# A change to a kernel

A Trainium2 kernel in raw Bass for eight cores. Each change is traced through the code before it is run; then its result is given, and at the end why.

## The inputs

From the reference program:

~~~python
D_MODEL = 1024
BATCH = 8
SEQ = 2048
DEPTH = 1
DEC_BATCH = 128
DEC_SEQ = 8
PAST_LEN = 16384
MIX_WIDTH = D_MODEL
SGU_WIDTH = MIX_WIDTH // 2
SGU_GROUPS = 8
SGU_GROUP_DIM = SGU_WIDTH // SGU_GROUPS
SGU_CHUNK = 128
RET_WIDTH = MIX_WIDTH - SGU_WIDTH
RET_HEADS = 4
RET_DK = RET_WIDTH // RET_HEADS
RET_DV = RET_WIDTH // RET_HEADS
RET_CHUNK = 128
ROPE_THETA = 10000.0
PLE_DIM = 256
RMS_EPS = 1e-6
LN_EPS = 1e-5
IN_WIDTH = 3 * SGU_WIDTH + RET_HEADS * (2 * RET_DK + 2 * RET_DV)
def setup_inputs(seed: int = 0) -> dict:
    key = jax.random.key(seed)
    ks = jax.random.split(key, 16)
    f32 = jnp.float32
    nrm = lambda k, shape, s: jax.random.normal(k, shape, f32) * s
    return {
        "x_prompt": nrm(ks[0], (BATCH, SEQ, D_MODEL), 1.0),
        "x_sample": nrm(ks[1], (DEC_BATCH, DEC_SEQ, D_MODEL), 1.0),
        "state_ret": nrm(ks[2], (DEPTH, DEC_BATCH, RET_HEADS, RET_DK, RET_DV), 0.5),
        "p_prompt": nrm(ks[3], (DEPTH, BATCH, SEQ, PLE_DIM), 1.0),
        "p_sample": nrm(ks[4], (DEPTH, DEC_BATCH, DEC_SEQ, PLE_DIM), 1.0),
        "w_in": nrm(ks[5], (DEPTH, D_MODEL, IN_WIDTH), D_MODEL ** -0.5),
        "w_out": nrm(ks[6], (DEPTH, MIX_WIDTH, D_MODEL), MIX_WIDTH ** -0.5),
        "norm_pre": 1.0 + nrm(ks[7], (DEPTH, D_MODEL), 0.05),
        "norm_post": 1.0 + nrm(ks[8], (DEPTH, D_MODEL), 0.05),
        "sgu_w": nrm(ks[9], (DEPTH, SGU_GROUPS, SGU_CHUNK, SGU_CHUNK), SGU_CHUNK ** -0.5),
        "sgu_b": 1.0 + nrm(ks[10], (DEPTH, SGU_GROUPS, SGU_CHUNK), 0.1),
        "sgu_ln": 1.0 + nrm(ks[11], (DEPTH, SGU_WIDTH), 0.05),
        "ret_gn": 1.0 + nrm(ks[12], (DEPTH, RET_HEADS * RET_DV), 0.05),
        "w_ple_proj": nrm(ks[13], (DEPTH, PLE_DIM, D_MODEL), PLE_DIM ** -0.5),
        "w_ple_gate": nrm(ks[14], (DEPTH, D_MODEL, D_MODEL), D_MODEL ** -0.5),
    }
~~~

## The kernel

This version passes the check below. Parts that the changes do not touch are left out, as marked.

~~~python
import numpy as np
from contextlib import ExitStack
import concourse.bass as bass
import concourse.mybir as mybir
from concourse.bass_utils import run_bass_kernel_spmd
F32 = mybir.dt.float32
BF16 = mybir.dt.bfloat16
ALU = mybir.AluOpType
AF = mybir.ActivationFunctionType
NCORES = 8
D = 1024
SEQ = 2048
# ... lines 13 to 19 left out
NSLOT = 4
# ... lines 21 to 74 left out
PLAIN_NAMES = [("wout", k) for k in range(4, 8)] + [("wple", k) for k in range(2)] + ["wsTs", "x4"]
# ... lines 76 to 85 left out
def build_program():
# ... lines 87 to 103 left out
    wsT_d = din("wsT", [128, 8, 128])
    wsTs_d = din("wsTs", [128, 8, 128])
# ... lines 106 to 113 left out
    with st:
# ... lines 115 to 126 left out
        dd = sb("dd", [128, 4, 128])
# ... lines 128 to 132 left out
        identb = sb("identb", [128, 128], BF16)
        wsT = sb("wsTb", [128, 8, 128], BF16)
        wsTs = sb("wsTsb", [128, 8, 128], BF16)
        mhalf = sb("mhalf", [128, 4])
        X = [sb("x%d" % i, [128, D]) for i in range(NSLOT)]
        A = [sb("xt%d" % i, [128, 8, 128], BF16) for i in range(NSLOT)]
        QK = [sb("qk%d" % i, [128, 8, 128], BF16) for i in range(NSLOT)]
        VX = [sb("vx%d" % i, [128, 512], BF16) for i in range(NSLOT)]
        KRB = [sb("kr%d" % i, [128, 512], BF16) for i in range(NSLOT)]
        SUB = [sb("su%d" % i, [128, 512]) for i in range(NSLOT)]
        PT = [sb("pt%d" % i, [128, 2, 128], BF16) for i in range(NSLOT)]
        RP = [sb("rope%d" % i, [128, 256]) for i in range(NSLOT)]
        QR = [sb("qr%d" % i, [128, 512], BF16) for i in range(NSLOT)]
        VB = [sb("vb%d" % i, [128, 512], BF16) for i in range(2)]
        VH = [sb("vh%d" % i, [128, 512], BF16) for i in range(2)]
        SC = [sb("sc%d" % i, [128, 4, 128], BF16) for i in range(2)]
        TMP = [sb("tmp%d" % i, [128, 512]) for i in range(6)]
        BA = [sb("ba%d" % i, [128, 1024]) for i in range(2)]
        Sst = sb("Sst", [128, 4, 128])
        Sbf = [sb("Sbf%d" % i, [128, 4, 128], BF16) for i in range(2)]
        stat = [sb("stat%d" % i, [128, 64]) for i in range(NSLOT)]
        ZZ = psum("z", [128, 1024])
# ... lines 155 to 166 stand in the diff
        d_y = [st.enter_context(nc.semaphore("d_y%d" % i)) for i in range(NSLOT)]
        d_st = [st.enter_context(nc.semaphore("d_st%d" % i)) for i in range(5)]
        d_wo = [st.enter_context(nc.semaphore("d_wo%d" % i)) for i in range(2)]
        d_wg = [st.enter_context(nc.semaphore("d_wg%d" % i)) for i in range(4)]
        d_sb = [st.enter_context(nc.semaphore("d_sb%d" % i)) for i in range(4)]
        d_ss = [st.enter_context(nc.semaphore("d_ss%d" % i)) for i in range(5)]
        d_c = sems("dma", "ld_ident ld_cf ld_gT ld_gln ld_gn ld_bT ld_gpost ld_p st_v st_sp st_yt0 st_yt1")
        def cfs(name):
            o, w = CF[name]
            return cf[:, o:o + w]
        def h4(ap):
            return ap.rearrange("p (h n) -> p h n", h=4)
        def flat(ap):
            return ap.rearrange("p k n -> p (k n)")
        stg = [stage[:, i * 1024:(i + 1) * 1024] for i in range(4)] + [xst[:], BA[0][:], BA[1][:]]
        stb = stage[:].bitcast(BF16)
        S0f = [stage[:, i * 512:(i + 1) * 512] for i in range(3)] + [SUB[2][:], SUB[3][:]]
        S0B_AT = [11, 12, 13, 14, 15, 2, 3, 4, 5, None, 0, 1, 6, 7, 8, 9]
        S0b = [SUB[2][:].bitcast(BF16)[:, 0:512] if j is None else stb[:, j * 512:(j + 1) * 512] for j in S0B_AT]
# ... lines 186 to 189 left out
        def sl(pos):
            return pos % NSLOT
# ... lines 192 to 194 left out
        def gb(i):
            return GG[:, i * 512:(i + 1) * 512]
        def kr_of(pos):
            return KRS if pos == SPOS else KRB[sl(pos)][:]
        def su_of(pos):
            return SUB[pos if pos < 4 else pos % 2][:]
# ... lines 201 to 224 left out
        def ms(pos):
            return sc_(pos, 1, 2)
        def rstd(pos):
            return sc_(pos, 2, 3)
        def rms(pos):
            return sc_(pos, 3, 4)
        def e2(pos):
            return sc_(pos, 4, 8)
        def gve(pos):
            return sc_(pos, 8, 12)
        def grs(pos):
# ... lines 236 to 238 left out
        def ms2(pos):
            return sc_(pos, 17, 18)
        def rstd2(pos):
            return sc_(pos, 18, 19)
        def mv(pos):
            return sc_(pos, 25, 27)
        def ve(pos):
            return sc_(pos, 27, 28)
        def rs(pos):
            return sc_(pos, 28, 29)
        def x_count(pos):
            return 16 * (pos // NSLOT + 1)
# ... lines 251 to 259 left out
        def sp_program(e):
            wd, wa = dve_s["wd"], act_s["wa"]
            def free_slot(name):
# ... lines 263 to 266 left out
                if was == "wsT":
                    e.wait_ge(dve_s["wsT"], 1)
                elif was[0] == "w":
                    e.wait_ge(wd, W_AT[was[1:]])
                    e.wait_ge(wa, W_AT[was[1:]])
                else:
                    e.wait_ge(wd if was[1] % 2 == 0 else wa, PLAIN_AT[was])
# ... lines 274 to 282 left out
            def x_load(pos):
                if pos >= NSLOT:
                    e.wait_ge(d_y[sl(pos)], x_count(pos - NSLOT))
                e.dma_start(out=X[sl(pos)][:], in_=x_d[TILE[pos]]).then_inc(d_x[sl(pos)], 16)
            def rope_load(pos):
                if pos >= NSLOT:
                    e.wait_ge(dve_s["rotk"], pos - NSLOT + 1)
                e.dma_start(out=RP[sl(pos)][:], in_=rope_d[TILE[pos]]).then_inc(d_rp[sl(pos)], 16)
            def xT_load(pos):
                if pos == 4:
                    e.wait_ge(wd, W_AT[SLOT_LIST[4][-1][1:]])
                    e.wait_ge(wa, W_AT[SLOT_LIST[4][-1][1:]])
                else:
                    e.wait_ge(pool_s["xt"], pos - 4)
                e.dma_start(out=xst[:], in_=xT_d[TILE[pos]]).then_inc(d_stg[4], 16)
            def p_load(pos):
                if pos > 0:
                    e.wait_ge(pool_s["pt"], pos)
                e.dma_start(out=pst[:], in_=pT_d[TILE[pos]]).then_inc(d_c["ld_p"], 16)
            def y_store(pos):
                e.wait_ge(dve_s["y"], pos + 1)
                dst = ys if pos == SPOS else yp[TILE[pos] * 128:(TILE[pos] + 1) * 128, :]
                e.dma_start(out=dst, in_=X[sl(pos)][:]).then_inc(d_y[sl(pos)], 16)
            def state_load(f):
# ... lines 307 to 309 left out
                if f == 19:
                    e.wait_ge(dve_s["mixa"], 4)
# ... lines 312 to 316 left out
            def state_store(b):
                i = (16 + b) % 5
                e.wait_ge(dve_s["s1"], b + 1)
                gi, h = b // 4, b % 4
                e.dma_start(out=ss_out[4 * gi:4 * gi + 4, h].rearrange("b d e -> d b e"), in_=h4(S0f[i])).then_inc(d_ss[i], 16)
            e.dma_start(out=cf[:, 0:128], in_=cf_d[:, 0:128]).then_inc(d_c["ld_ident"], 16)
            x_load(0)
            e.dma_start(out=gT[:], in_=gT_d).then_inc(d_c["ld_gT"], 16)
# ... lines 325 to 333 left out
            e.dma_start(out=cf[:, 128:CF_W], in_=cf_d[:, 128:CF_W]).then_inc(d_c["ld_cf"], 16)
# ... lines 335 to 338 left out
            e.dma_start(out=gln[:], in_=gvec_d[:, 1024:1536]).then_inc(d_c["ld_gln"], 16)
# ... lines 340 to 344 left out
            plain("wsT", wsT_d.rearrange("p g n -> p (g n)"))
            e.dma_start(out=gn[:], in_=gn_d).then_inc(d_c["ld_gn"], 16)
            e.dma_start(out=bT[:], in_=bT_d).then_inc(d_c["ld_bT"], 16)
# ... lines 348 to 356 left out
            e.dma_start(out=gpost[:], in_=gvec_d[:, 0:1024]).then_inc(d_c["ld_gpost"], 16)
# ... lines 358 to 362 left out
            plain("wsTs", wsTs_d.rearrange("p g n -> p (g n)"))
# ... lines 364 to 374 left out
            for pos in range(5, NPOS):
# ... lines 376 to 378 left out
                if pos == SPOS + 1:
                    e.wait_ge(dve_s["svn"], SPOS + 2)
                    e.dma_start(out=v_out, in_=tsv(SPOS)[:]).then_inc(d_c["st_v"], 16)
# ... lines 382 to 401 left out
            e.wait_ge(dve_s["S"], prompt_tiles(NCH))
            e.dma_start(out=sp_out.rearrange("h d e -> d h e"), in_=Sst[:]).then_inc(d_c["st_sp"], 16)
            y_store(NCH - 1)
            dst = yp[TILE[NCH] * 128:(TILE[NCH] + 1) * 128, :]
            for m in range(2):
                e.wait_ge(dve_s["ty"], m + 1)
                e.dma_start(out=dst[:, m * 512:(m + 1) * 512], in_=X[sl(NCH)][:, m * 512:(m + 1) * 512]).then_inc(d_c["st_yt%d" % m], 16)
            for i in range(NSLOT):
                e.wait_ge(d_y[i], 16 * len([p for p in range(NCH) if sl(p) == i]))
            for i in range(5):
                e.wait_ge(d_ss[i], 16 * len([b for b in range(16) if (16 + b) % 5 == i]))
            e.wait_ge(d_c["st_v"], 16)
            e.wait_ge(d_c["st_sp"], 16)
            e.wait_ge(d_c["st_yt0"], 16)
            e.wait_ge(d_c["st_yt1"], 16)
        def pe_program(e):
            wd, wa = dve_s["wd"], act_s["wa"]
            z_done = {nb: pe_s[Z_DONE[nb]] for nb in Z_DONE}
            z_free = {SU: act_s["su"], SV: act_s["sv"], SG: act_s["sg"], ZQ: dve_s["rotq"], ZK: dve_s["rotk"],
# ... lines 421 to 435 stand in the diff
                    if pos < 4:
                        e.wait_ge(dve_s["xtd"], pos + 1)
                        e.wait_ge(act_s["xta"], pos + 1)
                    else:
                        e.wait_ge(pool_s["xt"], pos - 3)
                i = Z_AT[pos, nb]
                if i >= 2:
                    p2, n2 = Z_ORDER[i - 2]
                    e.wait_ge(z_free[n2], p2 + 1)
                for k in range(8):
                    if pos == 0 and k % 2 == 0:
                        e.wait_ge(wd, W_AT[nb, k // 2])
                        e.wait_ge(wa, W_AT[nb, k // 2])
                    m = e.matmul(out=zb(pos, nb), lhsT=A[sl(pos)][:, k, :], rhs=win[:, k, nb * 512:(nb + 1) * 512], start=(k == 0), stop=(k == 7))
                m.then_inc(z_done[nb], 1)
            def qktr(pos):
                if pos >= 1:
                    e.wait_ge(pool_s["qr"], pos + 1)
                else:
                    e.wait_ge(dve_s["ident"], 1)
                    e.wait_ge(pool_s["qr"], 1)
                e.wait_ge(pool_s["kr"], pos + 1)
                for h in range(4):
                    e.transpose(out=PTv[:, h, :], in_=qr_of(pos)[:, h * 128:(h + 1) * 128], identity=identb[:])
                for h in range(4):
                    m = e.transpose(out=PTv[:, 4 + h, :], in_=kr_of(pos)[:, h * 128:(h + 1) * 128], identity=identb[:])
                m.then_inc(pe_s["qkt"], 1)
            def scores(pos):
# ... lines 464 to 467 left out
                m.then_inc(pe_s["sc"], 1)
            def uu(pos):
                e.wait_ge(pool_s["vh"], pos + 1)
                g = h4(gb(3))
                kr = KRB[sl(pos)]
                for h in range(4):
                    m = e.matmul(out=g[:, h, :], lhsT=kr[:, h * 128:(h + 1) * 128], rhs=VH[pos % 2][:, h * 128:(h + 1) * 128], start=True, stop=True)
                m.then_inc(pe_s["u"], 1)
            def oo(pos):
                t = TILE[pos]
                e.wait_ge(dve_s["sc"], pos + 1)
# ... lines 479 to 486 left out
            def sgu(pos):
                e.wait_ge(pool_s["vx7"], 1) if pos == SPOS else e.wait_ge(dve_s["vx"], pos + 1 if pos < SPOS else pos)
                if pos == 0:
                    e.wait_ge(dve_s["wsT"], 1)
                if pos == SPOS:
                    e.wait_ge(dve_s["wsTs"], 1)
                ps = gb(2)
                ws = wsTs if pos == SPOS else wsT
# ... lines 495 to 497 left out
            def mixtr(pos):
                e.wait_ge(dve_s["mixa"], pos + 1)
                e.wait_ge(pool_s["mixb"], pos + 1)
                for h in range(4):
                    e.transpose(out=PTv[:, h, :], in_=VX[sl(pos)][:, h * 128:(h + 1) * 128], identity=identb[:])
                for h in range(4):
                    m = e.transpose(out=PTv[:, 4 + h, :], in_=KRB[sl(pos)][:, h * 128:(h + 1) * 128], identity=identb[:])
                m.then_inc(pe_s["mxt"], 1)
            def out_half(pos, n):
                if n == 0:
                    e.wait_ge(act_s["mx"], pos + 1)
                for k in range(8):
                    if pos == 0 and n == 0:
                        if k >= 4:
                            e.wait_ge(wd if k % 2 == 0 else wa, PLAIN_AT["wout", k])
                        elif k % 2 == 0:
                            e.wait_ge(d_wo[k // 2], 16)
                    m = e.matmul(out=gb(og(pos) + n), lhsT=A[sl(pos)][:, k, :], rhs=wout[:, k, n * 512:(n + 1) * 512], start=(k == 0), stop=(k == 7))
                m.then_inc(pe_s["out"], 1)
            def x1tr(pos):
                e.wait_ge(dve_s["x1b"], pos + 1)
# ... lines 519 to 521 left out
            def gate(pos):
                e.wait_ge(act_s["x1"], pos + 1)
# ... lines 524 to 530 left out
            def ple(pos):
                e.wait_ge(pool_s["pt"], pos + 1)
                for n in range(2):
                    for k in range(2):
                        if pos == 0 and n == 0:
                            e.wait_ge(wd if k == 0 else wa, 31)
                        m = e.matmul(out=gb(pg(pos) + n), lhsT=PT[sl(pos)][:, k, :], rhs=wple[:, k, n * 512:(n + 1) * 512], start=(k == 0), stop=(k == 1))
                m.then_inc(pe_s["ple"], 1)
            def s_inter(b):
                if b == 0:
                    e.wait_ge(dve_s["ot"], SPOS)
# ... lines 542 to 548 left out
            def s_out():
                e.wait_ge(dve_s["sc"], SPOS + 1)
# ... lines 551 to 560 left out
            def s_upd(b):
                gi, h = b // 4, b % 4
                if b == 0:
                    e.wait_ge(dve_s["vm"], 1)
# ... lines 565 to 697 left out
            for pos in range(5, NCH):
# ... lines 699 to 708 left out
                e.wait_ge(dve_s["S"], prompt_tiles(u))
                ple(u - 1)
                fill(pos, 0, 1)
                e.wait_ge(act_s["x1"], u)
# ... lines 713 to 717 left out
                e.wait_ge(act_s["th"], u)
# ... lines 719 to 724 left out
                e.wait_ge(dve_s["th"], u)
# ... lines 726 to 728 left out
                if pos != SPOS:
                    uu(pos)
                    e.wait_ge(dve_s["ot"], u + 1)
                    if pos > SPOS:
                        e.wait_ge(dve_s["s1"], 16 - len(upd))
# ... lines 734 to 751 left out
            e.wait_ge(dve_s["mixa"], last)
            e.wait_ge(dve_s["S"], prompt_tiles(last - 1))
            ple(last - 2)
            z(last, SV)
            e.wait_ge(act_s["x1"], last - 1)
            qktr(last)
            z(last, ZV)
            e.wait_ge(dve_s["th"], last - 1)
# ... lines 760 to 763 left out
            e.wait_ge(dve_s["ot"], last)
            oo(last)
            z(last, SG)
            e.wait_ge(dve_s["sc"], last + 1)
            sgu(last)
            z(last, RG)
            e.wait_ge(act_s["th"], last - 1)
# ... lines 771 to 777 left out
            for n in range(2):
                for k in range(8):
                    m = e.matmul(out=ZZ[:, n * 512:(n + 1) * 512], lhsT=A[s][:, k, :], rhs=wout[:, k, n * 512:(n + 1) * 512], start=(k == 0), stop=(k == 7))
# ... lines 781 to 783 left out
            e.wait_ge(act_s["x1"], last)
            for k in range(8):
                e.matmul(out=gb(og(last - 1)), lhsT=A[sl(last - 1)][:, k, :], rhs=wgate[:, k, 0:512], start=(k == 0), stop=(k == 7))
            e.wait_ge(dve_s["mixa"], last + 1)
            e.wait_ge(dve_s["S"], prompt_tiles(last))
            ple(last - 1)
            e.wait_ge(dve_s["tx1b"], 1)
            for k in range(4):
                m = e.transpose(out=PTv[:, k, :], in_=QK[s][:, k, :], identity=identb[:])
            m.then_inc(pe_s["tx1"], 1)
            for k in range(8):
                m = e.matmul(out=gb(og(last - 1) + 1), lhsT=A[sl(last - 1)][:, k, :], rhs=wgate[:, k, 512:1024], start=(k == 0), stop=(k == 7))
            m.then_inc(pe_s["gate"], 1)
            e.wait_ge(dve_s["td"], 2)
            e.wait_ge(act_s["tx1a"], 1)
            for mm in range(2):
                for k in range(4):
                    e.matmul(out=ZZ[:, mm * 512:(mm + 1) * 512], lhsT=A[s][:, k, :], rhs=wgate[:, k, mm * 512:(mm + 1) * 512], start=(k == 0), stop=False)
                if mm == 0:
                    e.wait_ge(dve_s["tx1b"], 2)
                    for k in range(4, 8):
                        m = e.transpose(out=PTv[:, k, :], in_=QK[s][:, k, :], identity=identb[:])
                    m.then_inc(pe_s["tx1"], 1)
            e.wait_ge(act_s["th"], last)
            e.wait_ge(pool_s["pt"], last + 1)
# ... lines 809 to 813 left out
            for mm in range(2):
                for k in range(4, 8):
                    m = e.matmul(out=ZZ[:, mm * 512:(mm + 1) * 512], lhsT=A[s][:, k, :], rhs=wgate[:, k, mm * 512:(mm + 1) * 512], start=False, stop=(k == 7))
                m.then_inc(pe_s["tgate"], 1)
        def act_program(e):
            wa = act_s["wa"]
            def w_cast(nb, c):
                i, k = SLOT_OF["w", nb, c], 2 * c + 1
                if nb == ZQ and c == 0:
                    e.wait_ge(d_c["ld_gT"], 16)
                e.wait_ge(d_stg[i], 16 * SLOT_USE["w", nb, c])
                e.activation(out=win[:, k, nb * 512:(nb + 1) * 512], in_=stg[i][:, 512:1024], func=AF.Identity, scale=gT[:, k:k + 1]).then_inc(wa, 1)
            def plain(name, dst, scale):
                i = SLOT_OF[name]
                e.wait_ge(d_stg[i], 16 * SLOT_USE[name])
                if name[0] == "wout" and name[1] >= 4:
                    if name[1] == 5:
                        e.wait_ge(d_c["ld_gn"], 16)
                    e.activation(out=dst, in_=stg[i], func=AF.Identity, scale=gn[:, name[1] - 4:name[1] - 3]).then_inc(wa, 1)
                else:
                    e.activation(out=dst, in_=stg[i], func=AF.Copy, scale=scale).then_inc(wa, 1)
            def sq(pos):
                if pos == 4:
                    e.wait_ge(d_stg[SLOT_OF["x4"]], 16 * SLOT_USE["x4"])
                else:
                    e.wait_ge(d_x[sl(pos)], x_count(pos))
                xin = stg[SLOT_OF["x4"]] if pos == 4 else X[sl(pos)][:]
# ... lines 841 to 847 stand in the diff
                e.wait_ge(pool_s["rms"], pos + 1)
                e.wait_ge(pe_s["z_v"], pos + 1)
                e.activation(out=VB[pos % 2][:], in_=zb(pos, ZV), func=AF.Identity, scale=rms(pos)).then_inc(act_s["vb"], 1)
            def sv(pos):
                if pos == 0:
                    e.wait_ge(pool_s["rstd"], 4)
                if pos < 4:
                    e.wait_ge(pool_s["kr"], 2 if pos < 2 else 3)
                else:
                    e.wait_ge(pool_s["kr"] if pos == SPOS else pool_s["qr"], pos + 1)
                e.wait_ge(pe_s["z_sv"], pos + 1)
                e.activation(out=tsv(pos)[:], in_=zb(pos, SV), func=AF.Gelu_apprx_tanh, scale=rstd(pos)).then_inc(act_s["sv"], 1)
            def su(pos):
                e.wait_ge(pe_s["z_su"], pos + 1)
                e.activation(out=su_of(pos), in_=zb(pos, SU), func=AF.Gelu_apprx_tanh, scale=rstd(pos)).then_inc(act_s["su"], 1)
            def sg(pos):
                if pos < 4:
                    e.wait_ge(pool_s["mixb"], (2, 2, 3, 3)[pos])
                else:
                    e.wait_ge(pool_s["kr"], pos + 1)
                e.wait_ge(pe_s["z_sg"], pos + 1)
                e.activation(out=tsg(pos)[:], in_=zb(pos, SG), func=AF.Silu, scale=rstd(pos)).then_inc(act_s["sg"], 1)
            def g2(pos):
                if pos == 3:
                    e.wait_ge(pool_s["mixb"], 1)
                if pos == 4:
                    e.wait_ge(pool_s["sgm"], 4)
                if pos > 4:
                    e.wait_ge(pool_s["mixb"], pos)
                e.wait_ge(pe_s["z_rg"], pos + 1)
                e.activation(out=tg2(pos)[:], in_=zb(pos, RG), func=AF.Silu, scale=rstd(pos)).then_inc(act_s["g2"], 1)
            def qk(pos):
                e.wait_ge(pe_s["qkt"], pos + 1)
                e.activation(out=QK[sl(pos)][:], in_=PTv, func=AF.Copy).then_inc(act_s["qk"], 1)
            def sbf(pos):
                t = TILE[pos]
                e.wait_ge(dve_s["S"], prompt_tiles(pos))
                e.activation(out=Sbf[(t + 1) % 2][:], in_=Sst[:], func=AF.Copy).then_inc(act_s["sbf"], 1)
            def mx(pos):
                e.wait_ge(pe_s["mxt"], pos + 1)
                e.activation(out=A[sl(pos)][:], in_=PTv, func=AF.Copy).then_inc(act_s["mx"], 1)
            def dump(pos):
                e.wait_ge(pe_s["out"], 2 * pos + 2)
                e.activation(out=flat(A[sl(pos)][:]), in_=GG[:, og(pos) * 512:(og(pos) + 2) * 512], func=AF.Square, accum_out=ssq2(pos)).then_inc(act_s["dump"], 1)
            def x1(pos):
                e.wait_ge(pe_s["x1t"], pos + 1)
                e.activation(out=A[sl(pos)][:], in_=PTv, func=AF.Copy).then_inc(act_s["x1"], 1)
            def th(pos):
                if pos < 4:
                    e.wait_ge(dve_s["x1"], pos + 3) if pos < 2 else e.wait_ge(dve_s["y"], pos - 1)
# ... lines 898 to 900 left out
                e.activation(out=bth(pos)[:], in_=GG[:, gg(pos) * 512:(gg(pos) + 2) * 512], func=AF.Tanh, scale=0.5).then_inc(act_s["th"], 1)
            def so():
                e.wait_ge(pe_s["so"], 1)
                e.wait_ge(pool_s["mixb"], SPOS)
                e.activation(out=tot(SPOS)[:], in_=gb(4), func=AF.Copy).then_inc(act_s["so"], 1)
            sq(0)
            xta(0)
            for c in range(4):
                w_cast(ZQ, c)
            for p in range(1, 4):
                sq(p)
                xta(p)
# ... lines 913 to 973 left out
            x1(2)
            plain(("wple", 1), wple[:, 1, :], 0.5)
            th(1)
            sq(4)
            x1(3)
            th(2)
# ... lines 980 to 987 left out
            for pos in range(5, NCH):
                u = pos - 1
                th(u - 1)
# ... lines 991 to 1000 left out
                x1(u)
# ... lines 1002 to 1007 left out
            th(last - 2)
# ... lines 1009 to 1025 left out
            x1(last - 1)
            for n in range(2):
                e.wait_ge(pe_s["tx1"], n + 1)
                e.activation(out=A[s][:, 4 * n:4 * n + 4, :], in_=PTv[:, 4 * n:4 * n + 4, :], func=AF.Copy).then_inc(act_s["tx1a"], 1)
                if n == 0:
                    th(last - 1)
# ... lines 1032 to 1034 left out
        def dve_program(e):
            wd = dve_s["wd"]
            def w_cast(nb, c):
                i, k = SLOT_OF["w", nb, c], 2 * c
                if nb == ZQ and c == 0:
                    e.wait_ge(d_c["ld_gT"], 16)
                e.wait_ge(d_stg[i], 16 * SLOT_USE["w", nb, c])
                e.tensor_scalar(out=win[:, k, nb * 512:(nb + 1) * 512], in0=stg[i][:, 0:512], scalar1=gT[:, k:k + 1], scalar2=None, op0=ALU.mult).then_inc(wd, 1)
            def plain(name, dst, half=False):
                i = SLOT_OF[name]
                e.wait_ge(d_stg[i], 16 * SLOT_USE[name])
                if name[0] == "wout" and name[1] >= 4:
                    if name[1] == 4:
                        e.wait_ge(d_c["ld_gn"], 16)
                    e.tensor_scalar(out=dst, in0=stg[i], scalar1=gn[:, name[1] - 4:name[1] - 3], scalar2=None, op0=ALU.mult).then_inc(wd, 1)
                elif half:
                    e.tensor_scalar(out=dst, in0=stg[i], scalar1=0.5, scalar2=None, op0=ALU.mult).then_inc(wd, 1)
                else:
# ... lines 1053 to 1059 stand in the diff
                ra, rb = tq(pos) if nb == ZQ else tk(pos)
                z = zb(pos, nb)
                cos2 = RP[sl(pos)][:, 0:128].unsqueeze(1).to_broadcast([128, 4, 128])
                sin2 = RP[sl(pos)][:, 128:256].rearrange("p (a n) -> p a n", a=2).unsqueeze(1).to_broadcast([128, 4, 2, 64])
                if nb == ZQ:
                    e.wait_ge(d_rp[sl(pos)], x_count(pos))
                    if pos == 3:
                        e.wait_ge(pool_s["qr"], 1)
                    if pos == 4:
                        e.wait_ge(pool_s["sgm"], 4)
                    if pos > 4 and pos - 1 != SPOS:
                        e.wait_ge(dve_s["vx"], pos if pos <= SPOS else pos - 1)
                else:
                    if pos < 3:
                        e.wait_ge(pool_s["qr"], pos + 2)
                    elif pos == 3:
                        e.wait_ge(pool_s["kr"], 1)
                    elif pos == 4:
                        e.wait_ge(pool_s["mixb"], 4)
                    else:
                        e.wait_ge(pool_s["sgm"], pos)
                    if pos == SPOS + 1:
                        e.wait_ge(d_c["st_v"], 16)
                e.wait_ge(pe_s[Z_DONE[nb]], pos + 1)
                e.tensor_tensor(out=h4(ra[:]), in0=h4(z), in1=cos2, op=ALU.mult)
                e.tensor_tensor(out=rb[:].rearrange("p (h a n) -> p h a n", h=4, a=2),
                                in0=z.rearrange("p (h a n) -> p h a n", h=4, a=2)[:, :, ::-1, :], in1=sin2,
                                op=ALU.mult).then_inc(dve_s["rotq" if nb == ZQ else "rotk"], 1)
            def st6(pos):
                e.wait_ge(act_s["sv"], pos + 1)
                e.bn_stats(out=sc_(pos, 19, 25), in_=tsv(pos)[:]).then_inc(dve_s["st6"], 1)
            def mv_(pos):
                e.wait_ge(dve_s["st6"], pos + 1)
                e.bn_aggr(out=mv(pos), in_=sc_(pos, 19, 25)).then_inc(dve_s["mv"], 1)
            def svn(pos):
                t = tsv(pos)[:]
                e.wait_ge(pool_s["rs"], pos + 1)
                e.tensor_scalar(out=t, in0=t, scalar1=mv(pos)[:, 0:1], scalar2=rs(pos), op0=ALU.subtract, op1=ALU.mult).then_inc(dve_s["svn"], 1)
            def vx(pos):
                t = tsv(pos)[:]
                if pos == 0:
                    e.wait_ge(d_c["ld_gln"], 16)
                if pos == SPOS:
                    e.wait_ge(dve_s["svn"], pos + 1)
                    e.tensor_tensor(out=t, in0=t, in1=gln[:], op=ALU.mult).then_inc(dve_s["svn"], 1)
                else:
                    e.wait_ge(dve_s["svn"], pos + 1 if pos < SPOS else pos + 2)
                    e.tensor_tensor(out=VX[sl(pos)][:], in0=t, in1=gln[:], op=ALU.mult).then_inc(dve_s["vx"], 1)
            def scm(pos):
                g = h4(gb(2))
                if pos == 0:
                    e.wait_ge(pool_s["dd"], 1)
                e.wait_ge(pe_s["sc"], pos + 1)
                if pos == SPOS:
                    for h in range(4):
                        m = e.scalar_tensor_tensor(out=SC[pos % 2][:, h, :], in0=g[:, h, :], scalar=cfs("dcols")[:, h:h + 1], in1=cfs("tms"),
                                                   op0=ALU.mult, op1=ALU.mult)
                    m.then_inc(dve_s["sc"], 1)
                else:
                    e.tensor_tensor(out=SC[pos % 2][:], in0=g, in1=dd[:], op=ALU.mult).then_inc(dve_s["sc"], 1)
            def sup(pos):
# ... lines 1121 to 1123 left out
                if t > 0:
                    e.wait_ge(act_s["sbf"], t)
                    e.wait_ge(dve_s["S"], t)
                if t == 0:
                    e.tensor_copy(out=Sst[:], in_=u).then_inc(dve_s["S"], 1)
                else:
# ... lines 1130 to 1132 left out
                    m.then_inc(dve_s["S"], 1)
            def gst(pos, h):
# ... lines 1135 to 1137 left out
                if h == 3:
                    m.then_inc(dve_s["gst"], 1)
            def gmv(pos):
                e.wait_ge(dve_s["gst"], pos + 1)
                for h in range(4):
                    m = e.bn_aggr(out=sc_(pos, 53 + 2 * h, 55 + 2 * h), in_=sc_(pos, 29 + 6 * h, 35 + 6 * h))
                m.then_inc(dve_s["gmv"], 1)
            def ot(pos):
                t = tot(pos)
                if pos == 3:
                    e.wait_ge(pool_s["mixb"], 1)
                if pos == 4:
                    e.wait_ge(pool_s["sgm"], 2)
                if pos > 4:
                    e.wait_ge(pool_s["mixb"], pos)
                e.wait_ge(pool_s["grs"], pos + 1)
                for h in range(4):
                    m = e.tensor_scalar(out=t[:, h * 128:(h + 1) * 128], in0=h4(gb(ob(pos)))[:, h, :], scalar1=sc_(pos, 53 + 2 * h, 54 + 2 * h),
                                        scalar2=grs(pos)[:, h:h + 1], op0=ALU.subtract, op1=ALU.mult)
                m.then_inc(dve_s["ot"], 1)
            def sgb(pos):
                if pos == 0:
                    e.wait_ge(d_c["ld_bT"], 16)
# ... lines 1161 to 1163 left out
                e.tensor_tensor(out=g8, in0=g8, in1=bT[:, c:c + 8].unsqueeze(2).to_broadcast([128, 8, 64]), op=ALU.add).then_inc(dve_s["sgb"], 1)
            def mixa(pos):
                e.wait_ge(pool_s["sgm"], pos + 1)
                e.wait_ge(dve_s["sgb"], pos + 1)
                e.tensor_tensor(out=VX[sl(pos)][:], in0=su_of(pos), in1=gb(2), op=ALU.mult).then_inc(dve_s["mixa"], 1)
            def dmul(pos):
                g = GG[:, og(pos) * 512:(og(pos) + 2) * 512]
                if pos == 0:
                    e.wait_ge(d_c["ld_gpost"], 16)
                    e.wait_ge(act_s["wa"], 28)
                if 2 <= pos < 4:
                    e.wait_ge(dve_s["x1"], pos - 1)
                if pos >= 4:
                    e.wait_ge(dve_s["y"], 3) if pos == 4 else e.wait_ge(dve_s["x1"], pos)
                e.wait_ge(pool_s["rstd2"], pos + 1)
                e.scalar_tensor_tensor(out=bd(pos)[:], in0=g, scalar=rstd2(pos), in1=gpost[:], op0=ALU.mult, op1=ALU.mult).then_inc(dve_s["d"], 1)
            def x1(pos):
                e.wait_ge(dve_s["d"], pos + 1)
                e.tensor_tensor(out=X[sl(pos)][:], in0=X[sl(pos)][:], in1=bd(pos)[:], op=ALU.add).then_inc(dve_s["x1"], 1)
            def x1b(pos):
                e.wait_ge(dve_s["x1"], pos + 1)
                e.tensor_copy(out=flat(QK[sl(pos)][:]), in_=X[sl(pos)][:]).then_inc(dve_s["x1b"], 1)
            def thm(pos):
                e.wait_ge(act_s["th"], pos + 1)
                e.wait_ge(pe_s["ple"], pos + 1)
                e.scalar_tensor_tensor(out=bth(pos)[:], in0=bth(pos)[:], scalar=1.0, in1=GG[:, pg(pos) * 512:(pg(pos) + 2) * 512], op0=ALU.add, op1=ALU.mult).then_inc(dve_s["th"], 1)
            def yadd(pos):
                e.wait_ge(dve_s["th"], pos + 1)
                e.tensor_tensor(out=X[sl(pos)][:], in0=X[sl(pos)][:], in1=bth(pos)[:], op=ALU.add).then_inc(dve_s["y"], 1)
            def s1(b):
                i = (16 + b) % 5
                e.wait_ge(d_st[i], 16 * ((16 + b) // 5 - (2 if i else 3)))
                e.wait_ge(pe_s["su7"], b + 1)
                e.scalar_tensor_tensor(out=S0f[i], in0=S0f[i], scalar=float(GAM[b % 4] ** 8), in1=gb(4), op0=ALU.mult, op1=ALU.add).then_inc(dve_s["s1"], 1)
            def km(gi):
# ... lines 1199 to 1204 stand in the diff
            xtd(1)
            rot(0, ZQ)
            xtd(2)
            rot(1, ZQ)
            xtd(3)
            w_cast(ZK, 0)
            rot(2, ZQ)
            w_cast(ZK, 1)
            rot(3, ZQ)
            w_cast(ZK, 2)
            w_cast(ZK, 3)
            for p in range(4):
                w_cast(SV, p)
                rot(p, ZK)
            w_cast(SU, 0)
            w_cast(SU, 1)
            st6(0)
            w_cast(SU, 2)
            mv_(0)
            st6(1)
            w_cast(SU, 3)
            mv_(1)
            svn(0)
            w_cast(ZV, 0)
            vx(0)
            svn(1)
            w_cast(ZV, 1)
            vx(1)
            st6(2)
            st6(3)
# ... lines 1235 to 1237 left out
            svn(2)
            svn(3)
            scm(0)
            w_cast(ZV, 3)
            vx(2)
            vx(3)
            i1 = SLOT_OF["wsT"]
            e.wait_ge(d_stg[i1], 16 * SLOT_USE["wsT"])
            e.tensor_tensor(out=wsT[:], in0=stg[i1].rearrange("p (g n) -> p g n", g=8),
                            in1=cfs("tm").unsqueeze(1).to_broadcast([128, 8, 128]), op=ALU.mult).then_inc(dve_s["wsT"], 1)
# ... lines 1248 to 1252 left out
            for h in range(4):
                gst(0, h)
            gmv(0)
# ... lines 1256 to 1259 left out
            for h in range(4):
                gst(1, h)
            gmv(1)
            sup(2)
            ot(0)
            for c in range(2):
                w_cast(SG, c)
            for h in range(4):
                gst(2, h)
            gmv(2)
            ot(1)
            for c in range(2, 4):
                w_cast(SG, c)
            for h in range(4):
                gst(3, h)
            gmv(3)
            sup(3)
            ot(2)
            sgb(0)
            mixa(0)
            plain(("wout", 4), wout[:, 4, :])
            sgb(1)
            mixa(1)
            ot(3)
# ... lines 1284 to 1301 left out
            e.wait_ge(d_stg[i3], 16 * SLOT_USE["wsTs"])
            e.tensor_tensor(out=wsTs[:], in0=stg[i3].rearrange("p (g n) -> p g n", g=8),
                            in1=cfs("tms").unsqueeze(1).to_broadcast([128, 8, 128]), op=ALU.mult).then_inc(dve_s["wsTs"], 1)
# ... lines 1305 to 1323 left out
            for pos in range(5, NCH):
# ... lines 1325 to 1343 left out
                if pos == SPOS:
# ... lines 1345 to 1351 left out
                    e.wait_ge(pool_s["kr"], SPOS + 1)
                    for gi in range(3):
                        km(gi)
                    e.wait_ge(dve_s["km"], 3)
# ... lines 1356 to 1389 left out
            e.wait_ge(pool_s["rstd2"], last + 1)
            for n in range(2):
                c0, c1 = n * 512, (n + 1) * 512
                e.scalar_tensor_tensor(out=BA[0][:, c0:c1], in0=ZZ[:, c0:c1], scalar=rstd2(last), in1=gpost[:, c0:c1], op0=ALU.mult, op1=ALU.mult).then_inc(dve_s["td"], 1)
                e.wait_ge(dve_s["td"], n + 1)
                e.tensor_tensor(out=X[s][:, c0:c1], in0=X[s][:, c0:c1], in1=BA[0][:, c0:c1], op=ALU.add).then_inc(dve_s["tx1"], 1)
                e.wait_ge(dve_s["tx1"], n + 1)
                e.tensor_copy(out=flat(QK[s][:, 4 * n:4 * n + 4, :]), in_=X[s][:, c0:c1]).then_inc(dve_s["tx1b"], 1)
            thm(last - 1)
            yadd(last - 1)
            for m in range(2):
# ... lines 1401 to 1403 left out
                e.scalar_tensor_tensor(out=BA[0][:, c0:c1], in0=BA[0][:, c0:c1], scalar=1.0, in1=gb(m), op0=ALU.add, op1=ALU.mult).then_inc(dve_s["tg"], 1)
                e.wait_ge(dve_s["tg"], m + 1)
                e.tensor_tensor(out=X[s][:, c0:c1], in0=X[s][:, c0:c1], in1=BA[0][:, c0:c1], op=ALU.add).then_inc(dve_s["ty"], 1)
        def pool_program(e):
# ... lines 1408 to 1411 left out
            def chain(pos):
                e.wait_ge(act_s["sq"], pos + 1)
                e.tensor_scalar(out=ms(pos), in0=ssq(pos), scalar1=1.0 / D, scalar2=RMS_EPS, op0=ALU.mult, op1=ALU.add).then_inc(pool_s["ms"], 1)
                e.wait_ge(pool_s["ms"], pos + 1)
                e.tensor_tensor(out=rstd(pos), in0=ms(pos), in1=mhalf[:, 0:1], op=ALU.pow).then_inc(pool_s["rstd"], 1)
                if pos >= 4:
                    gn_eps(pos)
                e.wait_ge(pool_s["rstd"], pos + 1)
                e.tensor_tensor(out=rms(pos), in0=rstd(pos), in1=rstd(pos), op=ALU.mult).then_inc(pool_s["rms"], 1)
            def gn_eps(pos):
                if pos == 0:
                    e.wait_ge(d_c["ld_cf"], 16)
                e.tensor_scalar(out=e2(pos), in0=cfs("gepss" if pos == SPOS else "geps"), scalar1=ms(pos), scalar2=None, op0=ALU.mult).then_inc(pool_s["e2"], 1)
            def xt(pos):
                e.wait_ge(d_stg[4], 16 * (XT_USE0 + pos))
                e.wait_ge(pe_s["gate"], pos - 3)
                e.tensor_copy(out=flat(A[sl(pos)][:]), in_=xst[:]).then_inc(pool_s["xt"], 1)
            def pt(pos):
                e.wait_ge(d_c["ld_p"], 16 * (pos + 1))
                if pos >= 4:
                    e.wait_ge(pe_s["ple"], pos - 3)
                e.tensor_copy(out=flat(PT[sl(pos)][:]), in_=pst[:]).then_inc(pool_s["pt"], 1)
            def qr(pos):
                ra, rb = tq(pos)
                e.wait_ge(dve_s["rotq"], pos + 1)
                e.tensor_tensor(out=qr_of(pos), in0=ra[:], in1=rb[:], op=ALU.add).then_inc(pool_s["qr"], 1)
            def kr(pos):
                ra, rb = tk(pos)
                if pos == SPOS:
                    e.wait_ge(dve_s["wd"], 31)
                    e.wait_ge(act_s["wa"], 31)
                e.wait_ge(dve_s["rotk"], pos + 1)
                e.tensor_tensor(out=kr_of(pos), in0=ra[:], in1=rb[:], op=ALU.add).then_inc(pool_s["kr"], 1)
            def vh(pos):
                wk = cfs("wkvs" if pos == SPOS else "wkv")
                e.wait_ge(act_s["vb"], pos + 1)
                e.tensor_tensor(out=h4(VH[pos % 2][:]), in0=h4(VB[pos % 2][:]), in1=wk.unsqueeze(2).to_broadcast([128, 4, 128]), op=ALU.mult).then_inc(pool_s["vh"], 1)
            def lnr(pos):
                e.wait_ge(dve_s["mv"], pos + 1)
                e.tensor_scalar(out=ve(pos), in0=mv(pos)[:, 1:2], scalar1=LN_EPS, scalar2=None, op0=ALU.add).then_inc(pool_s["ve"], 1)
                e.wait_ge(pool_s["ve"], pos + 1)
                e.tensor_tensor(out=rs(pos), in0=ve(pos), in1=mhalf[:, 0:1], op=ALU.pow).then_inc(pool_s["rs"], 1)
            def sgm(pos):
                e.wait_ge(act_s["sg"], pos + 1)
                e.tensor_tensor(out=su_of(pos), in0=su_of(pos), in1=tsg(pos)[:], op=ALU.mult).then_inc(pool_s["sgm"], 1)
            def mixb(pos):
                e.wait_ge(act_s["g2"], pos + 1)
                e.wait_ge(dve_s["ot"], pos + 1)
                e.tensor_tensor(out=KRB[sl(pos)][:], in0=tot(pos)[:], in1=tg2(pos)[:], op=ALU.mult).then_inc(pool_s["mixb"], 1)
            def gnr(pos):
                gm = sc_(pos, 53, 61).rearrange("p (h a) -> p h a", h=4)
                e.wait_ge(pool_s["e2"], pos + 1)
                e.wait_ge(dve_s["gmv"], pos + 1)
                e.tensor_tensor(out=gve(pos), in0=gm[:, :, 1], in1=e2(pos), op=ALU.add).then_inc(pool_s["gve"], 1)
                e.wait_ge(pool_s["gve"], pos + 1)
                e.tensor_tensor(out=grs(pos), in0=gve(pos), in1=mhalf[:], op=ALU.pow).then_inc(pool_s["grs"], 1)
            def r2(pos):
                e.wait_ge(act_s["dump"], pos + 1)
                e.tensor_scalar(out=ms2(pos), in0=ssq2(pos), scalar1=1.0 / D, scalar2=RMS_EPS, op0=ALU.mult, op1=ALU.add).then_inc(pool_s["ms2"], 1)
                e.wait_ge(pool_s["ms2"], pos + 1)
                e.tensor_tensor(out=rstd2(pos), in0=ms2(pos), in1=mhalf[:, 0:1], op=ALU.pow).then_inc(pool_s["rstd2"], 1)
            def s0(b):
                if b == 0:
                    e.wait_ge(dve_s["wd"], 31)
                    e.wait_ge(act_s["wa"], 31)
                if b == 9:
                    e.wait_ge(dve_s["mixa"], 3)
                e.dma_start(out=h4(S0b[b]), in_=st_in[b].rearrange("h d e -> d h e")).then_inc(d_sb[b // 4], 16)
# ... lines 1480 to 1485 stand in the diff
            chain(3)
            e.wait_ge(d_c["ld_cf"], 16)
            for h in range(4):
                m = e.tensor_scalar(out=dd[:, h, :], in0=cfs("tm"), scalar1=cfs("dcol")[:, h:h + 1], scalar2=None, op0=ALU.mult)
            m.then_inc(pool_s["dd"], 1)
            qr(1)
            qr(2)
            gn_eps(0)
            qr(3)
            for p in range(1, 4):
                gn_eps(p)
            for p in range(4):
                kr(p)
            lnr(0)
            lnr(1)
            lnr(2)
            lnr(3)
            vh(0)
            vh(1)
            wout_load(0)
            vh(2)
            gnr(0)
            wout_load(1)
            vh(3)
            gnr(1)
            mixb(0)
            gnr(2)
            wgate_load(0)
            mixb(1)
            gnr(3)
            wgate_load(1)
            sgm(0)
            mixb(2)
            sgm(1)
            wgate_load(2)
            mixb(3)
            sgm(2)
            wgate_load(3)
            sgm(3)
            r2(0)
            r2(1)
            pt(0)
            r2(2)
            pt(1)
            r2(3)
            pt(2)
            xt(4)
            pt(3)
            qr(4)
            chain(4)
            xt(5)
            kr(4)
            vh(4)
            pt(4)
            lnr(4)
            xt(6)
            sgm(4)
            chain(5)
            gnr(4)
            pt(5)
# ... lines 1546 to 1550 left out
            for pos in range(5, NCH):
                u = pos - 1
                mixb(u)
                qr(pos)
                kr(pos)
                s0s(pos, 1)
                vh(pos)
                s0s(pos, 2)
                if pos + 2 < NPOS:
                    xt(pos + 2)
                if pos + 1 < NPOS:
                    pt(pos + 1)
# ... lines 1563 to 1567 left out
                if pos == SPOS:
                    e.wait_ge(dve_s["svn"], SPOS + 2)
                    e.tensor_copy(out=VX[sl(SPOS)][:], in_=tsv(SPOS)[:]).then_inc(pool_s["vx7"], 1)
# ... lines 1571 to 1588 left out
            e.tensor_scalar(out=sc_(q, 61, 62), in0=ssq2(q), scalar1=1.0 / D, scalar2=RMS_EPS, op0=ALU.mult, op1=ALU.add).then_inc(pool_s["tms"], 1)
            e.wait_ge(act_s["lsq"], 2)
            e.wait_ge(pool_s["tms"], 1)
            e.tensor_scalar(out=ms2(q), in0=sc_(q, 62, 63), scalar1=1.0 / D, scalar2=sc_(q, 61, 62), op0=ALU.mult, op1=ALU.add).then_inc(pool_s["ms2"], 1)
            e.wait_ge(pool_s["ms2"], q + 1)
            e.tensor_tensor(out=rstd2(q), in0=ms2(q), in1=mhalf[:, 0:1], op=ALU.pow).then_inc(pool_s["rstd2"], 1)
            e.wait_ge(act_s["tsq"], 1)
            e.tensor_scalar(out=sc_(last, 61, 62), in0=ssq2(last), scalar1=1.0 / D, scalar2=RMS_EPS, op0=ALU.mult, op1=ALU.add).then_inc(pool_s["tms"], 1)
            e.wait_ge(act_s["tsq"], 2)
            e.wait_ge(pool_s["tms"], 2)
            e.tensor_scalar(out=ms2(last), in0=sc_(last, 62, 63), scalar1=1.0 / D, scalar2=sc_(last, 61, 62), op0=ALU.mult, op1=ALU.add).then_inc(pool_s["ms2"], 1)
            e.wait_ge(pool_s["ms2"], last + 1)
            e.tensor_tensor(out=rstd2(last), in0=ms2(last), in1=mhalf[:, 0:1], op=ALU.pow).then_inc(pool_s["rstd2"], 1)
# ... lines 1602 to 1613 left out
def _prep(x_prompt, x_sample, state_ret, p_prompt, p_sample, w_in, w_out, norm_pre, norm_post,
# ... lines 1615 to 1624 left out
    wsT = np.ascontiguousarray(sgu_w.transpose(2, 0, 1))
    wsTs = np.zeros((128, 8, 128), np.float32)
# ... lines 1627 to 1656 left out
~~~

## The check

Each version is built for the chip and then run in the instruction-level simulator with its race detector on. The run must end, and the outputs must be finite and agree with the reference within bounds. A version can fail by a data race, a semaphore race, a deadlock, NaN or inf, wrong values, a read of memory that it has not written, or a refusal by the build. The simulator fills memory that was never written with NaN and refuses most reads of bytes that still belong to an earlier tile.

## Change 1, to the kernel above

~~~diff
--- before.py
+++ after.py
@@ -155,12 +155,14 @@
         TT = psum("t", [128, 512])
         GG = psum("g", [128, 2560])
         PTv = TT[:].bitcast(BF16).rearrange("p (k n) -> p k n", k=8)
+        GGb = GG[:].bitcast(BF16)
+        XB = [SUB[i][:].bitcast(BF16) for i in range(4)]
         def sems(eng, names):
             return {n: st.enter_context(nc.semaphore(eng + "_" + n)) for n in names.split()}
         pe_s = sems("pe", "xt z_su z_sv z_sg z_q z_k z_v z_rg qkt sc u o sgu mxt out x1t gate ple si so su7 tout tple tx1 tgate")
         act_s = sems("act", "sq xta wa vb sv su sg g2 qk sbf mx dump x1 th so lsq tsq tx1a tth")
-        dve_s = sems("dve", "ident xtd wd rotq rotk st6 mv svn vx sc S gst gmv ot mixa d x1 x1b th y vm km s1 sgb wsT wsTs td tx1 tx1b tg ty")
-        pool_s = sems("pool", "mhalf ms rstd rms e2 dd qr kr vh ve rs sgm mixb gve grs ms2 rstd2 pt xt vx7 tms")
+        dve_s = sems("dve", "ident xb xtd wd rotq rotk st6 mv svn vx sc S gst gmv ot mixa d x1 x1b th y vm km s1 sgb wsT wsTs td tx1 tx1b tg ty")
+        pool_s = sems("pool", "mhalf ms rstd rms e2 dd qr kr vh ve rs sgm mixb gve grs ms2 rstd2 pt xt vx7 tms xb")
         d_stg = [st.enter_context(nc.semaphore("d_stg%d" % i)) for i in range(NSTG)]
         d_x = [st.enter_context(nc.semaphore("d_x%d" % i)) for i in range(NSLOT)]
         d_rp = [st.enter_context(nc.semaphore("d_rp%d" % i)) for i in range(NSLOT)]
@@ -421,15 +423,17 @@
                       ZV: act_s["vb"], RG: act_s["g2"]}
             def xtr(pos):
                 g0 = 2 * (pos % 2)
-                gx = GG[:, g0 * 512:(g0 + 2) * 512].rearrange("p (k n) -> p k n", k=8)
-                e.wait_ge(d_x[sl(pos)], x_count(pos))
+                gx = GGb[:, g0 * 1024:(g0 + 1) * 1024].rearrange("p (k n) -> p k n", k=8)
                 if pos == 0:
-                    e.wait_ge(d_c["ld_ident"], 16)
+                    e.wait_ge(dve_s["ident"], 1)
+                    e.wait_ge(dve_s["xb"], 1)
+                else:
+                    e.wait_ge(pool_s["xb"], pos)
                 for n in range(2):
                     if pos >= 2:
                         e.wait_ge(dve_s["xtd"] if n == 0 else act_s["xta"], pos - 1)
                     for k in range(4 * n, 4 * n + 4):
-                        m = e.transpose(out=gx[:, k, :], in_=X[sl(pos)][:, k * 128:(k + 1) * 128], identity=cfs("ident"))
+                        m = e.transpose(out=gx[:, k, :], in_=XB[pos][:, k * 128:(k + 1) * 128], identity=identb[:])
                     m.then_inc(pe_s["xt"], 1)
             def z(pos, nb):
                 if nb == ZQ:
@@ -841,7 +845,7 @@
                 e.activation(out=flat(QK[sl(pos)][:]), in_=xin, func=AF.Square, accum_out=ssq(pos)).then_inc(act_s["sq"], 1)
             def xta(pos):
                 g0 = 2 * (pos % 2)
-                gx = GG[:, g0 * 512:(g0 + 2) * 512].rearrange("p (k n) -> p k n", k=8)
+                gx = GGb[:, g0 * 1024:(g0 + 1) * 1024].rearrange("p (k n) -> p k n", k=8)
                 e.wait_ge(pe_s["xt"], 2 * pos + 2)
                 e.activation(out=A[sl(pos)][:, 4:8, :], in_=gx[:, 4:8, :], func=AF.Copy).then_inc(act_s["xta"], 1)
             def vb(pos):
@@ -1053,7 +1057,7 @@
                     e.tensor_copy(out=dst, in_=stg[i]).then_inc(wd, 1)
             def xtd(pos):
                 g0 = 2 * (pos % 2)
-                gx = GG[:, g0 * 512:(g0 + 2) * 512].rearrange("p (k n) -> p k n", k=8)
+                gx = GGb[:, g0 * 1024:(g0 + 1) * 1024].rearrange("p (k n) -> p k n", k=8)
                 e.wait_ge(pe_s["xt"], 2 * pos + 1)
                 e.tensor_copy(out=A[sl(pos)][:, 0:4, :], in_=gx[:, 0:4, :]).then_inc(dve_s["xtd"], 1)
             def rot(pos, nb):
@@ -1199,6 +1203,8 @@
                 e.tensor_scalar(out=KM[gi], in0=KRS, scalar1=cfs("gm4")[:, gi:gi + 1], scalar2=None, op0=ALU.mult).then_inc(dve_s["km"], 1)
             e.wait_ge(d_c["ld_ident"], 16)
             e.tensor_copy(out=identb[:], in_=cfs("ident")).then_inc(dve_s["ident"], 1)
+            e.wait_ge(d_x[0], 16)
+            e.tensor_copy(out=XB[0], in_=X[0][:]).then_inc(dve_s["xb"], 1)
             xtd(0)
             for c in range(4):
                 w_cast(ZQ, c)
@@ -1480,6 +1486,9 @@
             e.memset(mhalf[:], -0.5).then_inc(pool_s["mhalf"], 1)
             e.wait_ge(pool_s["mhalf"], 1)
             chain(0)
+            for p in range(1, 4):
+                e.wait_ge(d_x[p], 16)
+                e.tensor_copy(out=XB[p], in_=X[p][:]).then_inc(pool_s["xb"], 1)
             chain(1)
             qr(0)
             chain(2)
~~~

### Trace

1. The hunks in order.
   - Names: `GGb` is GG viewed as bf16, [128, 5120]. `XB[i]` is SUB[i] viewed as bf16, [128, 1024]. New semaphores are dve `xb` and pool `xb`.
   - PE `xtr`: gx becomes `GGb[:, g0 * 1024:(g0 + 1) * 1024]`, the source becomes XB[pos], and the identity becomes identb. The waits on d_x and ld_ident give way to dve `ident`, dve `xb` and pool `xb`.
   - ACT `xta` and DVE `xtd`: the same new gx.
   - DVE head: d_x[0] wait, then a copy X[0] to XB[0], dve `xb` +1.
   - Pool: after chain(0), three waits on d_x[1..3] and copies to XB[1..3], pool `xb` +1 each.

2. Shapes and sizes. SUB[i] is 512 fp32, 2048 bytes, so XB has 1024 bf16 elements, equal to X's 1024 columns. `XB[pos][:, k * 128:(k + 1) * 128]` reaches 1024 at k = 7. XB has four entries; `xtr` addresses positions 0 to 3, since later positions take A from `xt` on pool. No SBUF or PSUM tensor is added, so space is unchanged.

3. Are the transposes legal? Input, identity and output are all bf16, and the Trainium skill on PSUM says that a transpose writes the input dtype uncast. Each output run is 128 elements, unit step, starting at a multiple of 256 bytes, so the pair-wise 4-byte writing lands every element at its own address. The PTv transposes in the code have the same form. Pool reads and writes only SBUF in its copies. Both hold.

4. Do values change? Formerly A = bf16(X) after an fp32 transpose; now bf16(X) is transposed and copied. The transpose moves elements, so A keeps the same rounding. `sq` still reads the fp32 X, so the norm is untouched.

5. Who writes the new source before PE reads it? Position 0: DVE waits `e.wait_ge(d_x[0], 16)`, copies, increments `xb`; PE waits for 1. The identity is guarded by `e.wait_ge(dve_s["ident"], 1)`. Position 1 waits pool xb >= 1, position 2 >= 2, position 3 >= 3, and the pool copies are made in order p = 1, 2, 3. Each d_x[p] reaches 16 with its first load. The dropped d_x wait is covered through the copy. Closed.

6. Can SUB be overwritten while XB is still needed? `su(pos)` writes SUB[pos] after `e.wait_ge(pe_s["z_su"], pos + 1)`. That matmul reads A[pos], which needs `xtd` and `xta` of that position (the wait under `nb == ZQ`), and those follow xtr(pos)'s completions. sgm and S0f/S0b uses come later. The definitions of tq and tk are among the left-out lines; the waits on `qr` in `rot` fit a ring over TMP. No overlap is visible.

7. Is there a cycle? ACT does sq(0), then xta(0) waits for xt = 2. Pool's chain(0) needs act sq = 1, which needs only d_x[0]. DVE needs ld_ident and d_x[0] before xtd(0), and PE needs those two DVE increments. For position 1 PE needs pool xb 1, which needs chain(0) and d_x[1]. DVE passes xtd(0), four w_casts, then xtd(1). Pool's chain(1) is now behind d_x[3]; the first DVE wait on its result is rot(3, ZQ)'s `qr` >= 1, after xtd(3), which needs x3 anyway. The placement of x_load(1..3) on SP is left out, but PE already needed those loads at these points. No cycle is found.

8. Which banks does gx cover now? Before, position 0 used fp32 columns 0..1023: k = 0..3 in bank 0 of GG and k = 4..7 in bank 1. After, g0 = 0 gives bf16 columns 0..1023, bytes 0..2047, so k = 0..3 lie at bytes 0..1023 and k = 4..7 at bytes 1024..2047, both in GG's first bank. For odd positions g0 = 2 gives bytes 4096..6143, all in its third bank.

9. Does anything separate the two halves? At position 0, PE issues k = 0..3, increments xt to 1, and with pos < 2 has no wait before k = 4..7. DVE's xtd(0) has `e.wait_ge(pe_s["xt"], 2 * pos + 1)`, that is xt >= 1, so it reads bytes 0..1023 while PE writes bytes 1024..2047 of the same bank and same partitions. No semaphore orders them. The bytes are disjoint, but the skill's PSUM page states that a different address in the same bank and quadrant still collides, raising PSUM_COLLISION with wrong data for the reader. Under the old layout DVE read bank 0 while PE wrote bank 1.

10. Do other pairs meet? xta(0) waits xt >= 2 and reads the upper half; nothing orders it after xtd(0), so ACT and DVE read one bank together, which the page names as a collision also. At position 2, n = 0 waits `xtd` >= 1 only; xta(0) may still be reading the bank that PE now writes. Position 1 with its own bank repeats step 9 at xt = 3, and position 3 at xt = 7.

11. Does the surrounding code allow such overlap elsewhere? In the tail, PE fills PTv 0..3, then waits `e.wait_ge(act_s["tx1a"], 1)` before filling 4..7 of that one bank, and it waits `td` >= 2 before rewriting ZZ. The printed code keeps engines apart by bank there, whereas the new `xtr` does not.

12. Weighing. Sources, lifetimes, values and the semaphore graph close. The unordered same-bank accesses of PE and DVE at position 0 come first, followed by the ACT and DVE pair, and are open on every schedule as far as ordering goes. If only byte overlap were checked, the version would pass, since all bytes are disjoint or ordered. The forecast is a PSUM bank conflict in the first transposes of x.

Verdict before the run: it fails with a data race (chance of passing: 24 in 100).

### Result

The version failed with a data race.

~~~text
PsumBankConflict: PSUM bank conflict (core 0): DVE READ(ps_g) and the earlier PE WRITE(ps_g) both use PSUM bank 3, partitions 0-31, and nothing orders them: the earlier instruction is PE instruction #8 and engine DVE is only synchronized with PE instructions through #4.
Prior Instruction I-393 :  PE Matmult out=[dt.bfloat16@ps_g_set+896:[[5120, 128], [1, 128]]] in=[dt.bfloat16@s_identb_set:[[128, 128], [1, 128]], dt.bfloat16@s_su0_set+896:[[1024, 128], [1, 128]]] start_tensor_calc=True stop_tensor_calc=True is_transpose=True tile_size=(128, 128) tile_position=(0, 0)  update:S[pe_xt]++1
Current Instruction I-4106 : DVE TensorCopy out=[dt.bfloat16@s_xt0_set:[[1024, 128], [1, 512]]] in=[dt.bfloat16@ps_g_set:[[5120, 128], [1, 512]]]  update:S[dve_xtd]++1
~~~

## Trying a fix

Step 9 found it: PE's eighth transpose writes `ps_g` at element 896 in bank 3, while DVE, synchronized through PE #4, reads element 0. The two halves need separate banks again, as the waits per half in `xtr` assume. This also cures step 10's pairs.

~~~diff
--- before.py
+++ after.py
@@ -424,5 +424,5 @@
             def xtr(pos):
                 g0 = 2 * (pos % 2)
-                gx = GGb[:, g0 * 1024:(g0 + 1) * 1024].rearrange("p (k n) -> p k n", k=8)
+                gx = GGb[:, g0 * 1024:(g0 + 2) * 1024].rearrange("p (k n) -> p k n", k=8)[:, :, 0:128]
                 if pos == 0:
                     e.wait_ge(dve_s["ident"], 1)
@@ -846,5 +846,5 @@
             def xta(pos):
                 g0 = 2 * (pos % 2)
-                gx = GGb[:, g0 * 1024:(g0 + 1) * 1024].rearrange("p (k n) -> p k n", k=8)
+                gx = GGb[:, g0 * 1024:(g0 + 2) * 1024].rearrange("p (k n) -> p k n", k=8)[:, :, 0:128]
                 e.wait_ge(pe_s["xt"], 2 * pos + 2)
                 e.activation(out=A[sl(pos)][:, 4:8, :], in_=gx[:, 4:8, :], func=AF.Copy).then_inc(act_s["xta"], 1)
@@ -1058,5 +1058,5 @@
             def xtd(pos):
                 g0 = 2 * (pos % 2)
-                gx = GGb[:, g0 * 1024:(g0 + 1) * 1024].rearrange("p (k n) -> p k n", k=8)
+                gx = GGb[:, g0 * 1024:(g0 + 2) * 1024].rearrange("p (k n) -> p k n", k=8)[:, :, 0:128]
                 e.wait_ge(pe_s["xt"], 2 * pos + 1)
                 e.tensor_copy(out=A[sl(pos)][:, 0:4, :], in_=gx[:, 0:4, :]).then_inc(dve_s["xtd"], 1)
~~~

Blocks 256 bf16 elements apart put k = 0..3 in one bank and k = 4..7 in the next, so `xtd` and `xta` again read separate banks and the `pos >= 2` waits guard each. Every run stays 128 contiguous elements, starting on a 4-byte boundary. No space or semaphore is added. The remaining risk is a left-out use of SUB or a load order on SP that the new pool copies disturb; neither shows in the printed lines. Chance of passing: 88 in 100.

The patched version passed the check.

The run confirms that no bank conflict is reported once the halves start 1024 bf16 elements apart, and that the outputs stay within bounds in the simulator; the patched version was not run on a chip. The patch cures the fault. It adds no wait and keeps the bf16 transposes, XB and the new semaphores; gx again spans two banks of GG per position. Its three edits ran together, so none is proven alone.

## Why change 1 failed

The decider is the bank rule, stated by the Trainium skill's page on PSUM: two engines in one bank and quadrant must be ordered even when their bytes are disjoint. Before the change, each fp32 half of gx filled a bank of its own, so the unordered read and write of each of positions 0 to 3 never shared one.

A chip can be harmed when the two accesses meet in time: that page measures TensorE writes against VectorE reads as `PSUM_COLLISION`, with mostly wrong data read.

The trace in hindsight. Step 9 decided it, on the arithmetic of step 8.

Step 7 has one slip: "the first DVE wait on its result is rot(3, ZQ)'s `qr`". That increment comes from `qr(0)`, which Pool issues after `chain(1)`; the conclusion stands.

Step 6's "ring over TMP" rested on left-out definitions, and step 7 on unprinted load order.

Step 10's further pairs, `xtd(0)` with `xta(0)` and `xta(0)` with `xtr(2)`, are absent from the patched version: DVE and ACT read different banks, and `xtr(2)` waits for `xtd` before the first half and for `xta` before the second. Whether they would be reported alone was not run. The second pair also rests on PE's unprinted order: `z(0, ZQ)` waits for `xta`, so if PE issues it before `xtr(2)`, that pair is ordered.

Step 12's doubt is settled: disjoint bytes do not satisfy the checker. The patched version keeps XB and its waits, so in the simulator the doubts of steps 6 and 7 close too.

To carry over. When PSUM data shrinks from fp32 to bf16, recompute which bank each half falls in. If one engine reads a half on a count raised before another engine writes the next half on the same partitions, the halves need separate banks or a wait. The same holds for halves that two engines only read, each with no order to the other.
